# Expert-loop gate/up weight streaming: fetch sizes per turn, new load semaphores, and the matching waits of the tensor engine

A Trainium2 kernel in raw Bass, reviewed for correctness before it was run.

## The reference

~~~python
import math
import jax
import jax.numpy as jnp
from jax import lax
import numpy as np
D_MODEL = 1024
BATCH = 1
SEQ = 256
DEPTH = 1
A_HEADS = 8
A_HEAD_DIM = 64
A_WIDTH = A_HEADS * A_HEAD_DIM
DILATED_PATTERNS = ((128, 1), (512, 4), (2048, 16))
BAND_BLOCK = 128
B_HEADS = 4
QK_NOPE_DIM = 128
QK_ROPE_DIM = 64
QK_HEAD_DIM = QK_NOPE_DIM + QK_ROPE_DIM
V_HEAD_DIM = 128
Q_LORA_RANK = 256
KV_LORA_RANK = 256
B_WIDTH = B_HEADS * V_HEAD_DIM
ROPE_THETA = 10000.0
Q_BLOCK = 128
MIX_WIDTH = A_WIDTH + B_WIDTH
IN_PROJ_WIDTH = 3 * A_WIDTH + Q_LORA_RANK + KV_LORA_RANK + QK_ROPE_DIM
NUM_BUCKETS = 32
MAX_DISTANCE = 2048
N_EXPERTS = 32
TOP_K = 4
D_FF = D_MODEL
SWIGLU_LIMIT = 7.0
SWIGLU_ALPHA = 1.702
EXPERT_BLOCK = 256
RMS_EPS = 1e-6
kernel_name = 'hybrid_dilated_mla_moe_block'
def rms_norm(x, g):
    xf = x.astype(jnp.float32)
    y = xf * lax.rsqrt(jnp.mean(xf * xf, axis=-1, keepdims=True) + RMS_EPS)
    return (y * g.astype(jnp.float32)).astype(x.dtype)
def t5_bucket(dist):
    max_exact = NUM_BUCKETS // 2
    df = jnp.maximum(dist, 1).astype(jnp.float32)
    log_bucket = max_exact + (jnp.log(df / max_exact) / math.log(MAX_DISTANCE / max_exact)
                              * (NUM_BUCKETS - max_exact)).astype(jnp.int32)
    log_bucket = jnp.minimum(log_bucket, NUM_BUCKETS - 1)
    return jnp.where(dist < max_exact, dist, log_bucket)
def apply_rope(x, cos, sin):
    x1, x2 = jnp.split(x, 2, axis=-1)
    c = cos[None, :, None, :].astype(x.dtype)
    s = sin[None, :, None, :].astype(x.dtype)
    return jnp.concatenate([x1 * c - x2 * s, x1 * s + x2 * c], axis=-1)
def dilated_branch(q, k, v, rel_bias, window, dilation):
    b, s, h, dh = q.shape
    steps = window // dilation
    n = b * dilation
    length = s // dilation
    nb = -(-length // BAND_BLOCK)
    lp = nb * BAND_BLOCK
    def to_classes(t):
        return t.reshape(b, length, dilation, h, dh).transpose(0, 2, 1, 3, 4).reshape(n, length, h, dh)
    def band(t):
        tp = jnp.pad(to_classes(t), ((0, 0), (BAND_BLOCK, lp - length), (0, 0), (0, 0)))
        tp = tp.reshape(n, nb + 1, BAND_BLOCK, h, dh)
        return jnp.concatenate([tp[:, :-1], tp[:, 1:]], axis=2)
    qb = jnp.pad(to_classes(q), ((0, 0), (0, lp - length), (0, 0), (0, 0))).reshape(n, nb, BAND_BLOCK, h, dh)
    kb = band(k)
    vb = band(v)
    qi = jnp.arange(BAND_BLOCK)[:, None]
    kj = jnp.arange(2 * BAND_BLOCK)[None, :]
    back = qi - kj + BAND_BLOCK
    blk = jnp.arange(nb)[:, None, None]
    valid = (back >= 0) & (back <= steps) & (blk * BAND_BLOCK + kj >= BAND_BLOCK)
    bias = rel_bias[t5_bucket(jnp.maximum(back, 0) * dilation)].astype(jnp.float32).transpose(2, 0, 1)
    scores = jnp.einsum('nbqhd,nbkhd->nbhqk', qb, kb).astype(jnp.float32) * (dh ** -0.5) + bias
    scores = jnp.where(valid[None, :, None], scores, -jnp.inf)
    m = jnp.max(scores, axis=-1, keepdims=True)
    p = jnp.exp(scores - m)
    den = jnp.sum(p, axis=-1)
    out = jnp.einsum('nbhqk,nbkhd->nbqhd', p, vb.astype(jnp.float32)) / den.transpose(0, 1, 3, 2)[..., None]
    lse = (m[..., 0] + jnp.log(den)).transpose(0, 1, 3, 2)
    def from_classes(t):
        t = t.reshape((n, lp) + t.shape[3:])[:, :length]
        t = t.reshape((b, dilation, length) + t.shape[2:])
        return jnp.swapaxes(t, 1, 2).reshape((b, s) + t.shape[3:])
    return from_classes(out), from_classes(lse)
def dilated_attention(q, k, v, rel_bias):
    results = [dilated_branch(q, k, v, rel_bias, w, d) for (w, d) in DILATED_PATTERNS]
    outs = jnp.stack([r[0] for r in results])
    lses = jnp.stack([r[1] for r in results])
    weights = jax.nn.softmax(lses, axis=0)
    return jnp.einsum('pbsh,pbshd->bshd', weights, outs).astype(q.dtype)
def causal_block_attention(q, k, v, scale):
    b, s, h, dqk = q.shape
    nq = s // Q_BLOCK
    qb = q.reshape(b, nq, Q_BLOCK, h, dqk).transpose(1, 0, 2, 3, 4)
    kpos = jnp.arange(s)
    def one_block(args):
        i, qblk = args
        qpos = i * Q_BLOCK + jnp.arange(Q_BLOCK)
        sc = jnp.einsum('bqhd,bkhd->bhqk', qblk, k).astype(jnp.float32) * scale
        sc = jnp.where(kpos[None, :] <= qpos[:, None], sc, -jnp.inf)
        p = jax.nn.softmax(sc, axis=-1)
        return jnp.einsum('bhqk,bkhd->bqhd', p.astype(v.dtype), v)
    out = lax.map(one_block, (jnp.arange(nq, dtype=jnp.int32), qb))
    return out.transpose(1, 0, 2, 3, 4).reshape(b, s, h, v.shape[-1])
def routed_experts(h, router_w, router_b, w_gate_up, b_gate_up, w_down, b_down):
    t, d = h.shape
    logits = (h @ router_w).astype(jnp.float32) + router_b.astype(jnp.float32)
    top_val, top_idx = lax.top_k(logits, TOP_K)
    gates = jax.nn.softmax(top_val, axis=-1)
    n_assign = t * TOP_K
    flat_e = top_idx.reshape(-1)
    order = jnp.argsort(flat_e)
    sorted_e = flat_e[order]
    tok = (order // TOP_K).astype(jnp.int32)
    counts = jnp.bincount(flat_e, length=N_EXPERTS)
    padded = (counts + EXPERT_BLOCK - 1) // EXPERT_BLOCK * EXPERT_BLOCK
    pad_end = jnp.cumsum(padded)
    pad_start = pad_end - padded
    start = jnp.cumsum(counts) - counts
    dest = pad_start[sorted_e] + (jnp.arange(n_assign) - start[sorted_e])
    n_blocks = -(-n_assign // EXPERT_BLOCK) + N_EXPERTS
    n_slots = n_blocks * EXPERT_BLOCK
    slot_tok = jnp.zeros((n_slots,), jnp.int32).at[dest].set(tok)
    slot_gate = jnp.zeros((n_slots,), jnp.float32).at[dest].set(gates.reshape(-1)[order])
    block_expert = jnp.clip(jnp.searchsorted(pad_end, jnp.arange(n_blocks) * EXPERT_BLOCK, side='right'),
                            0, N_EXPERTS - 1).astype(jnp.int32)
    xs = h[slot_tok].reshape(n_blocks, EXPERT_BLOCK, d)
    def expert_block(args):
        xb, e = args
        gu = xb @ w_gate_up[e] + b_gate_up[e]
        gate = jnp.minimum(gu[:, :D_FF], SWIGLU_LIMIT)
        up = jnp.clip(gu[:, D_FF:], -SWIGLU_LIMIT, SWIGLU_LIMIT)
        glu = gate * jax.nn.sigmoid(SWIGLU_ALPHA * gate)
        return ((up + 1.0) * glu) @ w_down[e] + b_down[e]
    ys = lax.map(expert_block, (xs, block_expert)).reshape(n_slots, d)
    ys = ys * slot_gate[:, None].astype(ys.dtype)
    return jax.ops.segment_sum(ys, slot_tok, num_segments=t)
def setup_inputs(seed: int = 0) -> dict:
    key = jax.random.key(seed)
    ks = jax.random.split(key, 20)
    f32 = jnp.float32
    def nrm(k, shape, scale):
        return jax.random.normal(k, shape, f32) * scale
    def gain(k, shape):
        return 1.0 + 0.02 * jax.random.normal(k, shape, f32)
    L = DEPTH
    return {
        'x': nrm(ks[0], (BATCH, SEQ, D_MODEL), 1.0),
        'attn_norm_g': gain(ks[1], (L, D_MODEL)),
        'w_in': nrm(ks[2], (L, D_MODEL, IN_PROJ_WIDTH), D_MODEL ** -0.5),
        'a_q_norm_g': gain(ks[3], (L, A_HEAD_DIM)),
        'a_k_norm_g': gain(ks[4], (L, A_HEAD_DIM)),
        'rel_bias': nrm(ks[5], (NUM_BUCKETS, A_HEADS), 0.5),
        'q_a_norm_g': gain(ks[6], (L, Q_LORA_RANK)),
        'w_q_b': nrm(ks[7], (L, Q_LORA_RANK, B_HEADS * QK_HEAD_DIM), Q_LORA_RANK ** -0.5),
        'kv_a_norm_g': gain(ks[8], (L, KV_LORA_RANK)),
        'w_kv_b': nrm(ks[9], (L, KV_LORA_RANK, B_HEADS * (QK_NOPE_DIM + V_HEAD_DIM)), KV_LORA_RANK ** -0.5),
        'b_q_norm_g': gain(ks[10], (L, QK_HEAD_DIM)),
        'b_k_norm_g': gain(ks[11], (L, QK_HEAD_DIM)),
        'w_out': nrm(ks[12], (L, MIX_WIDTH, D_MODEL), MIX_WIDTH ** -0.5),
        'ffn_norm_g': gain(ks[13], (L, D_MODEL)),
        'router_w': nrm(ks[14], (L, D_MODEL, N_EXPERTS), D_MODEL ** -0.5),
        'router_b': nrm(ks[15], (L, N_EXPERTS), 0.01),
        'w_gate_up': nrm(ks[16], (L, N_EXPERTS, D_MODEL, 2 * D_FF), D_MODEL ** -0.5),
        'b_gate_up': nrm(ks[17], (L, N_EXPERTS, 2 * D_FF), 0.02),
        'w_down': nrm(ks[18], (L, N_EXPERTS, D_FF, D_MODEL), D_FF ** -0.5),
        'b_down': nrm(ks[19], (L, N_EXPERTS, D_MODEL), 0.02),
    }
def reference(x, attn_norm_g, w_in, a_q_norm_g, a_k_norm_g, rel_bias, q_a_norm_g, w_q_b,
              kv_a_norm_g, w_kv_b, b_q_norm_g, b_k_norm_g, w_out, ffn_norm_g, router_w,
              router_b, w_gate_up, b_gate_up, w_down, b_down):
    b, s, d = x.shape
    pos = jnp.arange(s, dtype=jnp.float32)
    inv_freq = ROPE_THETA ** (-jnp.arange(0, QK_ROPE_DIM, 2, dtype=jnp.float32) / QK_ROPE_DIM)
    ang = pos[:, None] * inv_freq[None, :]
    cos, sin = jnp.cos(ang), jnp.sin(ang)
    splits = [A_WIDTH, 2 * A_WIDTH, 3 * A_WIDTH, 3 * A_WIDTH + Q_LORA_RANK,
              3 * A_WIDTH + Q_LORA_RANK + KV_LORA_RANK]
    for layer in range(DEPTH):
        h = rms_norm(x, attn_norm_g[layer])
        proj = h @ w_in[layer]
        qa, ka, va, cq, ckv, kpe = jnp.split(proj, splits, axis=-1)
        qa = rms_norm(qa.reshape(b, s, A_HEADS, A_HEAD_DIM), a_q_norm_g[layer])
        ka = rms_norm(ka.reshape(b, s, A_HEADS, A_HEAD_DIM), a_k_norm_g[layer])
        va = va.reshape(b, s, A_HEADS, A_HEAD_DIM)
        out_a = dilated_attention(qa, ka, va, rel_bias).reshape(b, s, A_WIDTH)
        qb = (rms_norm(cq, q_a_norm_g[layer]) @ w_q_b[layer]).reshape(b, s, B_HEADS, QK_HEAD_DIM)
        kv = (rms_norm(ckv, kv_a_norm_g[layer]) @ w_kv_b[layer]).reshape(b, s, B_HEADS, QK_NOPE_DIM + V_HEAD_DIM)
        k_nope, vb = kv[..., :QK_NOPE_DIM], kv[..., QK_NOPE_DIM:]
        k_pe = jnp.broadcast_to(kpe[:, :, None, :], (b, s, B_HEADS, QK_ROPE_DIM))
        kb = jnp.concatenate([k_nope, k_pe], axis=-1)
        qb = rms_norm(qb, b_q_norm_g[layer])
        kb = rms_norm(kb, b_k_norm_g[layer])
        qb = jnp.concatenate([qb[..., :QK_NOPE_DIM], apply_rope(qb[..., QK_NOPE_DIM:], cos, sin)], axis=-1)
        kb = jnp.concatenate([kb[..., :QK_NOPE_DIM], apply_rope(kb[..., QK_NOPE_DIM:], cos, sin)], axis=-1)
        out_b = causal_block_attention(qb, kb, vb, QK_HEAD_DIM ** -0.5).reshape(b, s, B_WIDTH)
        x = x + jnp.concatenate([out_a, out_b], axis=-1) @ w_out[layer]
        h2 = rms_norm(x, ffn_norm_g[layer]).reshape(b * s, d)
        y = routed_experts(h2, router_w[layer], router_b[layer], w_gate_up[layer], b_gate_up[layer],
                           w_down[layer], b_down[layer])
        x = x + y.reshape(b, s, d)
    return x
_drawn_inputs = setup_inputs
def setup_inputs(seed=0):
    import zlib
    import numpy as np
    out = dict(_drawn_inputs(seed))
    spreads = {}
    factors = {'attn_norm_g': 3.108,
     'a_q_norm_g': 2.935,
     'a_k_norm_g': 6.662,
     'q_a_norm_g': 4.427,
     'b_q_norm_g': 3.984,
     'b_k_norm_g': 4.424,
     'b_gate_up': 5.194,
     'b_down': 21.341,
     'kv_a_norm_g': 3.209,
     'ffn_norm_g': 2.863,
     'router_b': 10.185}
    for name, (base, spread) in spreads.items():
        noise = np.random.default_rng([zlib.crc32(name.encode()), seed]).standard_normal(out[name].shape)
        drawn = base * np.exp(spread * noise) if base else spread * noise
        out[name] = jnp.asarray(drawn.astype(out[name].dtype))
    for name, factor in factors.items():
        out[name] = (out[name] * factor).astype(out[name].dtype)
    return out
~~~

## The kernel before

This version passed the check below.

Parts that the change does not touch are left out, as marked.

~~~python
from contextlib import ExitStack
import numpy as np
import concourse.bass as bass
from concourse import mybir
F32 = mybir.dt.float32
BF16 = mybir.dt.bfloat16
I32 = mybir.dt.int32
ALU = mybir.AluOpType
ACT = mybir.ActivationFunctionType
AX = mybir.AxisListType.X
P = 128
SEQ, D = 256, 1024
TT = SEQ // P
KD = D // P
HALF = 512
A_HEADS, A_DIM, A_WIDTH = 8, 64, 512
B_HEADS, NOPE, ROPE, V_DIM = 4, 128, 64, 128
QK_DIM = NOPE + ROPE
LORA = 256
C_COL = 3 * A_WIDTH
KPE_COL = C_COL + 2 * LORA
IN_W = KPE_COL + ROPE
EXPERTS, TOP_K, FF = 32, 4, 1024
LIMIT, ALPHA = 7.0, 1.702
EPS = 1e-6
BUCKETS, MAX_DIST = 32, 2048
NEG = -1e30
LOW = -3e38
SLOT = 64
MAX_MORE = 16
MORE = MAX_MORE + 2
SLOTS = EXPERTS + MORE
GAIN_DMAS = 9
NCHUNK, DCHUNK = 4, 2
def constants():
    eye = np.eye(P, dtype=np.float32)
    iota = np.tile(np.arange(1, 65, dtype=np.float32), (P, 1))
# ... lines 38 to 47 left out
    slot_expert = np.tile(np.arange(EXPERTS, dtype=np.float32), (P, 1))
    eye3 = np.tile(np.eye(EXPERTS, dtype=np.float32), (4, 1))
# ... lines 50 to 54 left out
    bucket = np.where(d < half, np.maximum(d, 0), np.minimum(log_b, BUCKETS - 1))
    count = sum(((d >= 0) & (d <= w) & (d % r == 0)).astype(np.float32) for w, r in ((128, 1), (512, 4), (2048, 16)))
    onehot = (bucket[None, :] == np.arange(BUCKETS)[:, None]).astype(np.float32)
    lnc = np.where(count > 0, np.log(np.maximum(count, 1)), NEG).astype(np.float32)
    c_rel = np.concatenate([onehot, np.tile(lnc, (BUCKETS, 1))], 1)
    return np.ascontiguousarray(c_all, np.float32), np.ascontiguousarray(c_rel, np.float32)
C_SMALL = P + 64 + EXPERTS
C_ALL_W = C_SMALL + 2 * P + TT * ROPE * 2 + 128 + 2 * P + 1 + EXPERTS
class Steps:
    def __init__(self, sem, names):
        self.sem, self.names, self.next = sem, list(names), 0
        assert len(set(self.names)) == len(self.names)
    def at(self, name):
        return self.names.index(name) + 1
    def done(self, name, instruction):
        assert self.names[self.next] == name, (self.names[self.next], name)
        self.next += 1
        instruction.then_inc(self.sem, 1)
def layer_kernel(nc, x, attn_norm_g, w_in, a_q_norm_g, a_k_norm_g, rel_bias, q_a_norm_g, w_q_b, kv_a_norm_g,
                 w_kv_b, b_q_norm_g, b_k_norm_g, w_out, ffn_norm_g, router_w, router_b, w_gate_up, b_gate_up,
                 w_down, b_down, c_all, c_rel, out):
    with ExitStack() as ctx:
        def sb(name, shape, dt=F32):
            return ctx.enter_context(nc.sbuf_tensor(name, shape, dt))
        def sem(name):
            return ctx.enter_context(nc.semaphore(name))
        ring = sb("ring", [P, 2 * KD * 2 * FF])
        dring = sb("dring", [P, 2 * KD * D])
        GU = [ring[:, b * KD * 2 * FF:(b + 1) * KD * 2 * FF].rearrange("p (k n) -> p k n", k=KD) for b in range(2)]
        DN = [dring[:, b * KD * D:(b + 1) * KD * D].rearrange("p (k n) -> p k n", k=KD) for b in range(2)]
# ... lines 85 to 101 left out
        dram_rev = nc.dram_tensor("dram_rev", (A_HEADS, 384), F32)
        dram_bias = nc.dram_tensor("dram_bias", (P, A_HEADS, 384), F32)
# ... lines 104 to 129 left out
        GROUPS = 4
        GROUP = KD * 2 * FF // GROUPS
        def chunks_of(g, chunks=NCHUNK, groups=GROUPS):
            return range(g * chunks // groups, (g + 1) * chunks // groups)
        def group(t, g):
            return t[:, g * GROUP:(g + 1) * GROUP].rearrange("p (k n) -> p k n", k=KD)
        w_k, w_q, w_v = (group(ring, g) for g in range(3))
        CE_W = IN_W - C_COL
        CE_HALF = CE_W // 2
        w_ce = ring[:, 3 * GROUP:3 * GROUP + KD * CE_W].rearrange("p (k n) -> p k n", k=KD)
        w_out_sb = [group(dring, g) for g in range(2)]
        T = ring[:, KD * 2 * FF:]
# ... lines 142 to 203 left out
        R = gu_flat
# ... lines 205 to 215 left out
        PAIR = 2 * SLOT
        y_out = ring[:, 0:2 * D].rearrange("p (t n) -> p t n", t=TT)
        bank = [ctx.enter_context(nc.psum_tensor(f"bank{i}", [P, HALF], F32)) for i in range(8)]
# ... lines 219 to 239 left out
        jobs += [("vA0", "act", "vA0"), ("vB0", "dve", "vB0")]
        jobs += [(f"P1{g}", "dve" if g % 2 else "act", f"P1{g}") for g in range(6)]
        jobs += [("vA1", "act", "vA1"), ("vB1", "dve", "vB1")]
        tail = {"oP00": 0, "oP01": 1, "hT00": 4, "oP10": 2, "hT01": 5, "oP11": 3, "lg0": 4, "hT10": 5, "rank0": 4, "lg1": 5, "hT11": 4, "rank1": 5}
        bank_at = [n % 8 for n in range(len(jobs))] + [(len(jobs) + n) % 8 for n in tail.values()]
        ps_gate, ps_up, ps_a, ps_b = (bank[(len(jobs) + n) % 8] for n in range(4, 8))
        jobs += [(n, "dve", n if n[:4] != "rank" else f"posr{n[4]}") for n in tail]
        tail_done = ("oP00", "oP01", "hT00", "oP10", "hT01", "oP11a", "lg0", "hT10", "rank0", "oP11", "hT11", "lg1", "rank1")
        job_at = {n: i for i, (n, _, _) in enumerate(jobs)}
        def bank_of(name):
            return bank[bank_at[job_at[name]]]
        y_acc = [[bank_of(f"oP{t}{h}") for h in range(2)] for t in range(TT)]
        pe_steps, dve_steps, act_steps, pool_steps = sem("pe_steps"), sem("dve_steps"), sem("act_steps"), sem("pool_steps")
        PE = Steps(pe_steps, list(first_done) + [n for n, _, _ in jobs[:-len(tail)] if n not in first_done] + list(tail_done) + ["cnt", "cum", "gateT", "table"])
        ACTS = Steps(act_steps,
# ... lines 255 to 263 left out
        DVE = Steps(dve_steps,
                    ["gA", "xT00", "xT01", "rx0", "rel", "xT10", "xT11", "rx1", "rc0", "gB", "ga", "gb", "cT0", "rc1", "cT1"]
                    + [f"{n}{t}" for t in range(2) for n in ("sumq", "rq", "sumk", "addk", "rk", "sumA", "rAq", "rAk", "nscale", "kpe", "kscale")]
                    + [f"{n}{t}" for t in range(2) for n in ("tnq", "taq")]
                    + [f"s0h{h}" for h in range(0, 4)] + ["max00"] + [f"s0h{h}" for h in range(4, 8)] + ["max01"]
                    + [f"s0h{h}" for h in range(8, 12)] + ["max02"]
                    + [f"s1h{h}" for h in range(0, 4)] + ["max10", "rden0"] + [f"s1h{h}" for h in range(4, 8)] + ["max11", "rden10"]
                    + [f"s1h{h}" for h in range(8, 12)] + ["max12", "rden11", "n12", "n13", "vB0", "rden12", "n14", "n15"]
                    + ["P11", "P13", "P15", "vB1"]
                    + ["low", "low4", "first0"]
                    + ["oP00", "y_seed00", "oP01", "hT00", "r20", "y_seed01", "oP10", "hT01", "y_seed10", "x_zero0", "x_zero1", "lg0"]
                    + [f"{n}0" for n in ("max8_", "top", "nm1_", "rep", "mask")]
                    + ["hT10", "posr0", "sel00", "oP11", "hT11", "r21", "lg1"]
                    + [f"{n}1" for n in ("max8_", "top", "nm1_", "rep", "mask")]
                    + ["posr1", "sel01", "y_seed11", "cnt", "x1", "x2", "x3"]
                    + [f"{n}{t}" for t in range(2) for n in ("gm", "gden", "grd", "gate")]
                    + ["cum", "td", "tge", "tlt", "tA", "tR", "tE"]
                    + ["table", "pairsum", "turns_fetch", "turns_less",
                       "slots_e", "main_e", "first_m", "first"])
        POOL = Steps(pool_steps,
                     ["half", "px0", "px1"]
                     + [f"{n}{t}" for t in range(2) for n in ("pc", "gk", "kc", "ks1", "ks2", "kadd")]
                     + [f"{n}{t}" for t in range(2) for n in ("gq", "qc", "qs1", "qs2", "qadd", "pq", "pk", "pa")]
                     + ["n00", "n01", "n02", "n10", "n11", "zero_y", "zero_G", "p20", "p21"])
        ld = {n: sem("ld_" + n) for n in ("x0", "x1", "g_attn", "gains", "ident", "const", "wCK0", "wCK1", "wCK2", "wCK4", "wCK6", "wQ", "wV", "lora", "rel", "small", "wout0", "wout1",
                                          "bias_a", "b_gu", "b_dn", "gain_pk")}
        st_rev, st_bias = sem("st_rev"), sem("st_bias")
        st_out = sem("st_out")
        gu_loaded = [[sem(f"gu_loaded{b}{c}") for c in range(NCHUNK)] for b in range(2)]
        dn_loaded = [sem(f"dn_loaded{b}") for b in range(2)]
        gu_used, dn_used = sem("gu_used"), sem("dn_used")
        select_steps, sel_ready, onehot_ready = sem("select_steps"), sem("sel_ready"), sem("onehot_ready")
        xet_done, xet_ready = sem("xet_done"), sem("xet_ready")
        gt_done, gt_ready = sem("gt_done"), sem("gt_ready")
        gate_ready, up_ready, upgate_ready = sem("gate_ready"), sem("up_ready"), sem("upgate_ready")
        sig_ready, h_ready = sem("sig_ready"), sem("h_ready")
        t_done, hT_ready = sem("t_done"), sem("hT_ready")
        y_ready, y_final, out_ready = sem("y_ready"), sem("y_final"), sem("out_ready")
        dn_last, y_last0, y_last1, out_dve = sem("dn_last"), sem("y_last0"), sem("y_last1"), sem("out_dve")
        dn_early = [sem(f"dn_early{n}") for n in range(3)]
        dn_end = [sem(f"dn_end{q}") for q in range(2)]
        SEL_OPS = 4
        def fill(t, c, n=1):
            return t[:, c * (KD // NCHUNK):(c + n) * (KD // NCHUNK), :]
        def gu_dram(e, c, n=1):
            w = w_gate_up[e] if isinstance(e, int) else w_gate_up[bass.ds(e, 1)].rearrange("a d f -> (a d) f")
            return w.rearrange("(p k) f -> p k f", k=KD)[:, c * (KD // NCHUNK):(c + n) * (KD // NCHUNK), :]
        def dn_dram(e, c):
            rows = FF // DCHUNK
            w = w_down[e] if isinstance(e, int) else w_down[bass.ds(e, 1)].rearrange("a d f -> (a d) f")
            return w[c * rows:(c + 1) * rows, :].rearrange("(p k) f -> p k f", p=P)
        def dn_whole(e):
            w = w_down[e] if isinstance(e, int) else w_down[bass.ds(e, 1)].rearrange("a d f -> (a d) f")
            return w.rearrange("(c p k) f -> p c k f", c=DCHUNK, p=P)
        def dn_fill(b, c):
            return DN[b][:, c * (KD // DCHUNK):(c + 1) * (KD // DCHUNK), :]
        SLABS = ((0, 1), (1, 1), (2, 2), (4, 2), (6, 2))
        block = ctx.enter_context(nc.Block())
        @block.sync
        def _(sp):
# ... lines 324 to 342 left out
            for g, done in ((3, "pE1"), (0, "pK1"), (1, "pQ1")):
                sp.wait_ge(pe_steps, PE.at(done))
                for c in chunks_of(g):
                    sp.dma_start(fill(GU[0], c), gu_dram(0, c)).then_inc(gu_loaded[0][c], 16)
            for g in range(GROUPS):
                if g == 0:
                    sp.wait_ge(dve_steps, DVE.at("max12"))
                if g == 2:
                    sp.wait_ge(pe_steps, PE.at("pV1"))
                    for c in chunks_of(2):
                        sp.dma_start(fill(GU[0], c), gu_dram(0, c)).then_inc(gu_loaded[0][c], 16)
                    sp.wait_ge(pe_steps, PE.at("vB1"))
                for c in chunks_of(g):
                    sp.dma_start(fill(GU[1], c), gu_dram(1, c)).then_inc(gu_loaded[1][c], 16)
            def first_down(b, c, q):
                k = slice(2 * q, 2 * q + 2)
                sp.dma_start(dn_fill(b, c)[:, k, :], dn_dram(b, c)[:, k, :]).then_inc(dn_loaded[b], 16)
            first_down(1, 0, 1)
            sp.wait_ge(pe_steps, PE.at("oP10"))
            first_down(0, 0, 0)
            first_down(0, 0, 1)
            sp.wait_ge(pe_steps, PE.at("oP11a"))
            first_down(0, 1, 0)
            sp.wait_ge(pe_steps, PE.at("oP11"))
            first_down(0, 1, 1)
            first_down(1, 1, 1)
            sp.wait_ge(pe_steps, PE.at("lg1"))
            first_down(1, 0, 0)
            sp.wait_ge(dve_steps, DVE.at("y_seed11"))
            first_down(1, 1, 0)
            def expert(slot):
                if isinstance(slot, int):
                    return slot
                return sp.value_load(slot_e[0:1, bass.ds(slot, 1)], min_val=0, max_val=EXPERTS - 1)
            def fetch_gate_up(i, b):
                e = expert(i * 2 + (b + 2))
                n = 1 if isinstance(i, int) else 2
                for c in range(0, NCHUNK, n):
                    sp.wait_ge(gu_used, i * (2 * NCHUNK) + (b * NCHUNK + c + n))
                    sp.dma_start(fill(GU[b], c, n), gu_dram(e, c, n)).then_inc(gu_loaded[b][c - c % 2], 16)
                return e
            def fetch(i):
                for b in range(2):
                    e = fetch_gate_up(i, b)
                    if isinstance(i, int):
                        for c in range(DCHUNK):
                            sp.wait_ge(dn_used, i * (2 * DCHUNK) + (b * DCHUNK + c + 1))
                            sp.dma_start(dn_fill(b, c), dn_dram(e, c)).then_inc(dn_loaded[b], 16)
                    else:
                        sp.wait_ge(dn_used, i * (2 * DCHUNK) + (b + 1) * DCHUNK)
                        sp.dma_start(DN[b].rearrange("p (c k) n -> p c k n", c=DCHUNK), dn_whole(e)).then_inc(dn_loaded[b], 16)
            def fetch_last(i):
                e = [fetch_gate_up(i, b) for b in range(2)]
                for n, (b, c) in enumerate(((0, 0), (0, 1), (1, 0))):
                    sp.wait_ge(dn_used, i * (2 * DCHUNK) + n + 1)
                    sp.dma_start(dn_fill(b, c), dn_dram(e[b], c)).then_inc(dn_early[n], 16)
                sp.wait_ge(dn_used, i * (2 * DCHUNK) + 2 * DCHUNK)
                for q in range(2):
                    k = 2 * q
                    sp.dma_start(dn_fill(1, 1)[:, k:k + 2, :], dn_dram(e[1], 1)[:, k:k + 2, :]).then_inc(dn_end[q], 16)
            fetch(0)
            sp.wait_ge(dve_steps, DVE.at("turns_less"))
            turns_fetch = sp.value_load(turns[0:1, 1:2], min_val=EXPERTS // 2 - 2, max_val=(EXPERTS + MAX_MORE) // 2 - 2)
            sp.wait_ge(dve_steps, DVE.at("main_e"))
            with sp.Fori(1, turns_fetch) as i:
                fetch(i)
            fetch_last(turns_fetch)
            for t in range(TT):
                for h in range(2):
                    sp.wait_ge(out_ready if h == 0 else out_dve, t + 1)
                    half = slice(h * HALF, (h + 1) * HALF)
                    sp.dma_start(out[0, t * P:(t + 1) * P, half], y_out[:, t, half]).then_inc(st_out, 16)
            sp.wait_ge(st_out, 16 * 2 * TT)
        @block.tensor
        def _(pe):
            def begin(name):
                n = job_at[name]
                last_here = [m for m in range(n) if bank_at[m] == bank_at[n]][-1:]
                for m in last_here:
                    _, engine, step = jobs[m]
                    if engine == "dve":
                        pe.wait_ge(dve_steps, DVE.at(step))
                    else:
                        pe.wait_ge(act_steps, ACTS.at(step))
                return bank_of(name)
            pe.wait_ge(ld["ident"], 16)
            pe.wait_ge(ld["g_attn"], 16)
            b = begin("gA")
            PE.done("gA", nc.tensor.transpose(b[:, 0:8], gr_a, ident[0:8, 0:8]))
            def turn_in(t):
                pe.wait_ge(ld[f"x{t}"], 16)
                for g in range(2):
                    b = begin(f"xT{t}{g}")
                    for j in range(4):
# ... lines 437 to 467 left out
            for k0, n in SLABS:
                slab(0, k0, n, banks)
                if k0 == 2:
                    b = begin("rel")
                    pe.wait_ge(ld["rel"], 32)
                    PE.done("rel", nc.tensor.matmul(b[0:A_HEADS, 0:384], rel_sb, rel_tab[:, 0:384], start=True, stop=True))
            turn_in(1)
            banks = {n: begin(n) for n in ("pC1", "pE1", "pK1")}
# ... lines 476 to 508 left out
            def scores(t, even, odd):
# ... lines 510 to 514 left out
                for pair in zip(*(heads_of[n][1] for n in (even, odd))):
                    outs = [banks[place_of[t, h][0]][:, place_of[t, h][1] * nk:(place_of[t, h][1] + 1) * nk] for h in pair]
                    if pair[0] < A_HEADS:
                        for n, h, o in zip((even, odd), pair, outs):
                            r = slice(64 * (h % 2), 64 * (h % 2) + 64)
                            last[n] = nc.tensor.matmul(o, qTa[r, h // 2, t * P:(t + 1) * P], kTa[r, h // 2, 0:nk], start=True, stop=True)
                    else:
                        for h, o in zip(pair, outs):
                            nc.tensor.matmul(o, qTn[:, h - A_HEADS, t * P:(t + 1) * P], kTn[:, h - A_HEADS, 0:nk], start=True, stop=False)
                        for n, h, o in zip((even, odd), pair, outs):
                            g = h - A_HEADS
                            r = slice(64 * (g % 2), 64 * (g % 2) + 64)
                            last[n] = nc.tensor.matmul(o, qTr[r, g // 2, t * P:(t + 1) * P], kTr[r, g // 2, 0:nk], start=False, stop=True)
                for n in (even, odd):
                    PE.done(n, last[n])
# ... lines 530 to 540 left out
            for h in range(8):
                pe.wait_ge(act_steps, ACTS.at(f"P0{h // 4}"))
                last = nc.tensor.matmul(b[64 * (h % 2):64 * (h % 2) + 64, (h // 2) * P:(h // 2 + 1) * P], value(h, 0),
                                        probT0[:, h * P:(h + 1) * P], start=True, stop=True)
            PE.done("vA0", last)
            b = begin("vB0")
            pe.wait_ge(act_steps, ACTS.at("P02"))
            for h in range(8, 12):
                last = nc.tensor.matmul(b[:, (h - 8) * P:(h - 7) * P], value(h, 0), probT0[:, h * P:(h + 1) * P], start=True, stop=True)
            PE.done("vB0", last)
            for g in range(6):
                if g < 2:
                    pe.wait_ge(pool_steps, POOL.at(f"n1{g}"))
                else:
                    pe.wait_ge(dve_steps, DVE.at(f"n1{g}"))
                turn(f"P1{g}", [prob[1][:, 2 * g + j // 2, (j % 2) * P:(j % 2 + 1) * P] for j in range(4)])
# ... lines 557 to 561 left out
            for j in range(4):
                if j % 2:
                    pe.wait_ge(dve_steps, DVE.at(f"P1{j}"))
                else:
                    pe.wait_ge(act_steps, ACTS.at(f"P1{j}"))
                for kt in range(2):
# ... lines 568 to 610 left out
            pe.wait_ge(dve_steps, DVE.at("mask0"))
            PE.done("rank0", nc.tensor.matmul(b[:, 0:EXPERTS], before, mask[:, 0, :], start=True, stop=True))
            PE.done("oP11", out_part(b_last, 1, 1, range(6, KD)))
            b_lg1 = begin("lg1")
            logits(1, range(0, 4), b_lg1)
            turn_x(1, 1)
            def gather(blocks=range(KD), tiles=range(TT), zeroed=False):
                for k in blocks:
                    o = (ps_a if k < KD // 2 else ps_b)[:, (k % 4) * PAIR:(k % 4 + 1) * PAIR]
                    for t in tiles:
                        last = nc.tensor.matmul(o, hn[:, t, k * P:(k + 1) * P], sel[:, t, :], start=t == 0 and not zeroed, stop=t == TT - 1,
                                                skip_group_check=zeroed)
                return last
            pe.wait_ge(dve_steps, DVE.at("sel00"))
            pe.wait_ge(act_steps, ACTS.at("hn0"))
            gather(range(0, 4), (0,), zeroed=True)
            PE.done("lg1", logits(1, range(4, KD), b_lg1))
            gather(range(4, KD), (0,), zeroed=True)
            b = begin("rank1")
            nc.tensor.matmul(b[:, 0:EXPERTS], ones, mask[:, 0, :], start=True, stop=False)
            pe.wait_ge(dve_steps, DVE.at("mask1"))
            PE.done("rank1", nc.tensor.matmul(b[:, 0:EXPERTS], before, mask[:, 1, :], start=False, stop=True))
            pe.wait_ge(dve_steps, DVE.at("sel01"))
            pe.wait_ge(act_steps, ACTS.at("hn1"))
            gather(range(0, 4), (1,), zeroed=True).then_inc(xet_done, 1)
            gather(range(4, KD), (1,), zeroed=True).then_inc(xet_done, 1)
            def scatter():
                for t in range(TT):
                    for h in range(2):
                        nc.tensor.matmul(y_acc[t][h][:, :], GT[:, t * P:(t + 1) * P], y_sb[:, h, :],
                                         start=False, stop=False, skip_group_check=True)
            def add_bias(b):
                for u, ps in enumerate((ps_gate, ps_up)):
                    for h in range(2):
                        rows = slice((2 * u + h) * EXPERTS, (2 * u + h + 1) * EXPERTS)
                        nc.tensor.matmul(ps[64 * h:64 * h + 64, :], onehot[rows, b, :], b_gu[rows, :], start=False, stop=False,
                                         tile_position=(rows.start, 64 * h))
            def gate_up(i, b, pieces):
                for c in pieces:
                    if isinstance(i, int):
                        pe.wait_ge(gu_loaded[b][c], 16)
                    elif c % 2 == 0:
                        pe.wait_ge(gu_loaded[b][c], (i + 2) * 16)
                    pe.wait_ge(xet_ready, i * 2 + (1 if c < NCHUNK // 2 else 2))
                    for k in range(c * KD // NCHUNK, (c + 1) * KD // NCHUNK):
                        for u, ps in enumerate((ps_gate, ps_up)):
                            for h in range(2):
                                last = nc.tensor.matmul(ps[64 * h:64 * h + 64, :], xeT[:, k, b * SLOT:(b + 1) * SLOT],
                                                        GU[b][:, k, u * FF + h * HALF:u * FF + (h + 1) * HALF],
                                                        start=k == 0, stop=k == KD - 1)
                    last.then_inc(gu_used, 1)
            def pair_of_experts(i, first):
                for b in range(2):
                    n = i * 2 + b
                    gate_up(i, b, range(0, 1))
                    if first and b == 0:
                        pe.wait_ge(xet_ready, 2)
                        nc.tensor.matmul(cnt_ps, mask[:, 0, :], ones[:, 0:1], start=True, stop=False)
                        PE.done("cnt", nc.tensor.matmul(cnt_ps, mask[:, 1, :], ones[:, 0:1], start=False, stop=True))
                    gate_up(i, b, range(1, 2))
                    pe.wait_ge(onehot_ready, n + 1)
                    add_bias(b)
                    if first and b == 0:
                        pe.wait_ge(dve_steps, DVE.at("x3"))
                        PE.done("cum", nc.tensor.matmul(cum_ps, before[0:EXPERTS, 0:EXPERTS], extra[0:EXPERTS, :], start=True, stop=True))
                    gate_up(i, b, range(2, 3))
                    if first and b == 0:
                        pe.wait_ge(dve_steps, DVE.at("gate1"))
                        for t in range(TT):
                            last = nc.tensor.transpose(gate_ps[:, t * P:(t + 1) * P], gate[:, t, :], ident)
                        PE.done("gateT", last)
                        pe.wait_ge(dve_steps, DVE.at("tE"))
                        PE.done("table", nc.tensor.matmul(table_ps, ones[0:EXPERTS, :], table_in, start=True, stop=True))
                    gate_up(i, b, range(3, 4))
                    if b == 0:
                        if first:
                            pe.wait_ge(dve_steps, DVE.at("table"))
                            pe.wait_ge(ld["b_dn"], 16)
                        pe.wait_ge(y_ready, n + 1)
                        scatter()
                        pe.wait_ge(sel_ready, i * 2 + 1)
                        for t in range(TT):
                            last = nc.tensor.transpose(ps_b[:, t * P:(t + 1) * P], selG[:, t, :], ident)
                        last.then_inc(gt_done, 1)
                    else:
                        pe.wait_ge(y_ready, n + 1)
                        pe.wait_ge(gt_ready, i + 1)
                        pe.wait_ge(sel_ready, i * 2 + 2)
                        gather(range(0, 4)).then_inc(xet_done, 1)
                        gather(range(4, KD)).then_inc(xet_done, 1)
                    pe.wait_ge(h_ready, n + 1)
                    for c in range(4):
                        last = nc.tensor.transpose(ps_gate[:, c * P:(c + 1) * P], g_sb[:, c * P:(c + 1) * P], ident)
                    last.then_inc(t_done, 1)
                    pe.wait_ge(hT_ready, n + 1)
                    if b == 1:
                        pe.wait_ge(xet_ready, i * 2 + 3)
                    pe.wait_ge(dn_loaded[b], 64 if isinstance(i, int) else (i + 5) * 16)
                    for c in range(DCHUNK):
                        for k in range(4):
                            o = k * P + c * SLOT
                            for h in range(2):
                                last = nc.tensor.matmul(ps_a[64 * h:64 * h + 64, :], hT[:, o:o + SLOT], DN[b][:, c * 4 + k, h * HALF:(h + 1) * HALF],
                                                        start=c == 0 and k == 0, stop=c == DCHUNK - 1 and k == 3)
                        last.then_inc(dn_used, 1)
            cnt_ps, cum_ps, table_ps = ps_b[0:EXPERTS, 0:1], ps_b[0:EXPERTS, 8:9], ps_b[:, 64:64 + 3 * MORE]
            gate_ps = ps_a[0:EXPERTS, 0:SEQ]
            pe.wait_ge(ld["b_gu"], 64)
            def last_pair(i):
                for b in range(2):
                    n = i * 2 + b
                    gate_up(i, b, range(0, 2))
                    pe.wait_ge(onehot_ready, n + 1)
                    add_bias(b)
                    gate_up(i, b, range(2, 4))
                    if b == 0:
                        pe.wait_ge(y_ready, n + 1)
                        scatter()
                        pe.wait_ge(sel_ready, i * 2 + 1)
                        for t in range(TT):
                            last = nc.tensor.transpose(ps_b[:, t * P:(t + 1) * P], selG[:, t, :], ident)
                        last.then_inc(gt_done, 1)
                    if b == 1:
                        down_last(i, 0, 0, ps_a, hT)
                    pe.wait_ge(h_ready, n + 1)
                    for c in range(4):
                        last = nc.tensor.transpose(ps_gate[:, c * P:(c + 1) * P], g_sb[:, c * P:(c + 1) * P], ident)
                    last.then_inc(t_done, 1)
                    if b == 0:
                        pe.wait_ge(hT_ready, n + 1)
                down_last(i, 0, 1, ps_a, hT).then_inc(dn_last, 1)
                pe.wait_ge(gt_ready, i + 1)
                pe.wait_ge(hT_ready, i * 2 + 2)
                down_last(i, 1, 0, ps_b, hT_last)
                down_last(i, 1, 1, ps_b, hT_last).then_inc(dn_last, 1)
            def down_last(i, b, c, ps, h_sb):
                if (b, c) != (1, DCHUNK - 1):
                    pe.wait_ge(dn_early[b * DCHUNK + c], 16)
                for k in range(4):
                    if (b, c) == (1, DCHUNK - 1) and k % 2 == 0:
                        pe.wait_ge(dn_end[k // 2], 16)
                    o = k * P + c * SLOT
                    for h in range(2):
                        last = nc.tensor.matmul(ps[64 * h:64 * h + 64, :], h_sb[:, o:o + SLOT], DN[b][:, c * 4 + k, h * HALF:(h + 1) * HALF],
                                                start=c == 0 and k == 0, stop=c == DCHUNK - 1 and k == 3)
                return last
            pair_of_experts(0, True)
            pe.wait_ge(dve_steps, DVE.at("turns_less"))
            turns_less = pe.value_load(turns[0:1, 0:1], min_val=EXPERTS // 2 - 1, max_val=(EXPERTS + MAX_MORE) // 2 - 1)
            with pe.Fori(1, turns_less) as i:
                pair_of_experts(i, False)
            last_pair(turns_less)
            for h, copied in ((0, y_last0), (1, y_last1)):
                pe.wait_ge(copied, 2)
                for t in range(TT):
                    nc.tensor.matmul(y_acc[t][h][:, :], GT[:, t * P:(t + 1) * P], y_sb[:, h, :],
                                     start=False, stop=True, skip_group_check=True).then_inc(y_final, 1)
        @block.scalar
        def _(act):
# ... lines 770 to 893 left out
            def pair_of_experts(i):
                for b in range(2):
# ... lines 896 to 900 left out
                    if b == 0:
                        act.wait_ge(gt_done, i + 1)
                        nc.scalar.activation(GT, ps_b[:, 0:SEQ], ACT.Copy).then_inc(gt_ready, 1)
                    act.wait_ge(dn_used, (n + 1) * DCHUNK)
                    for h in range(2):
                        last = nc.scalar.activation(y_sb[64 * b:64 * b + 64, h, :], ps_a[64 * h:64 * h + 64, :], ACT.Copy)
# ... lines 907 to 925 left out
            turns_less = act.value_load(turns[0:1, 0:1], min_val=EXPERTS // 2 - 1, max_val=(EXPERTS + MAX_MORE) // 2 - 1)
            with act.Fori(1, turns_less) as i:
                pair_of_experts(i)
            last_pair(turns_less)
        @block.vector
        def _(dve):
            V = nc.vector
# ... lines 933 to 1000 left out
            def masked(t, m):
                nk = (t + 1) * P
                for h in range(4 * m, 4 * m + 4):
                    n, j = place_of[t, h]
                    r = r_a[:, t, h:h + 1] if h < 8 else r_q[:, t, h - 8:h - 7]
                    add = bias_a[:, h, SEQ - nk:SEQ] if h < 8 else causal[:, SEQ - nk:SEQ]
                    DVE.done(f"s{t}h{h}", V.scalar_tensor_tensor(prob[t][:, h, :], ps(n)[:, j * nk:(j + 1) * nk], r, add, ALU.mult, ALU.add))
                own(f"s{t}h{4 * m + 3}")
                DVE.done(f"max{t}{m}", V.tensor_reduce(n_max[:, t, 4 * m:4 * m + 4], prob[t][:, 4 * m:4 * m + 4, :], AX, ALU.max, negate=True))
            def reciprocals(name, t, h0, n):
                dve.wait_ge(act_steps, ACTS.at(f"e{t}{h0 + n - 1}"))
# ... lines 1012 to 1104 left out
            E = EXPERTS
# ... lines 1106 to 1143 left out
            own("pairsum")
            DVE.done("turns_fetch", V.tensor_scalar(turns[0:1, 1:2], pairs[0:1], float(EXPERTS // 2 - 2), None, ALU.add))
            DVE.done("turns_less", V.tensor_scalar(turns[0:1, 0:1], pairs[0:1], float(EXPERTS // 2 - 1), None, ALU.add))
            DVE.done("slots_e", V.tensor_copy(slot_e[0:1, EXPERTS:SLOTS], table[0:1, 2 * MORE:3 * MORE]))
# ... lines 1148 to 1161 left out
            def hidden(n):
                dve.wait_ge(gu_used, (n + 1) * NCHUNK)
                V.tensor_scalar(g_sb, ps_gate[:, :], LIMIT, None, ALU.min).then_inc(gate_ready, 1)
                V.tensor_scalar(u_sb, ps_up[:, :], LIMIT, -LIMIT, ALU.min, ALU.max).then_inc(up_ready, 1)
# ... lines 1166 to 1172 left out
            def pair_of_experts(i):
                for b in range(2):
                    hidden(i * 2 + b)
                    if b == 0:
                        dve.wait_ge(select_steps, (i + 1) * SEL_OPS)
                        dve.wait_ge(gt_done, i + 1)
                        select()
                    else:
                        for m in take_tokens():
                            dve.wait_ge(xet_done, (i + 1) * 2 + m)
            own("first")
            pair_of_experts(0)
            turns_less = dve.value_load(turns[0:1, 0:1], min_val=EXPERTS // 2 - 1, max_val=(EXPERTS + MAX_MORE) // 2 - 1)
            with dve.Fori(1, turns_less) as i:
                pair_of_experts(i)
            for b in range(2):
# ... lines 1189 to 1196 left out
        def _(pool):
            G = nc.gpsimd
# ... lines 1199 to 1250 left out
            def slot_expert(n):
                if isinstance(n, int):
                    return n
                return pool.value_load(slot_e[0:1, bass.ds(n, 1)], min_val=0, max_val=EXPERTS - 1)
# ... lines 1255 to 1260 left out
            def pair_of_experts(i):
                for b in range(2):
                    select(b, i * 2 + (b + 2))
                for b in range(2):
                    e = slot_expert(i * 2 + (b + 2))
                    pool.wait_ge(gu_used, i * (2 * NCHUNK) + (b + 1) * NCHUNK)
                    G.tensor_copy(onehot[:, b, :], eye3[:, bass.ds(e, 1)].to_broadcast([P, SLOT])).then_inc(onehot_ready, 1)
            pool.wait_ge(dve_steps, DVE.at("first"))
            pair_of_experts(0)
            turns_less = pool.value_load(turns[0:1, 0:1], min_val=EXPERTS // 2 - 1, max_val=(EXPERTS + MAX_MORE) // 2 - 1)
            with pool.Fori(1, turns_less) as i:
                pool.wait_ge(sel_ready, i * 2 + 1)
                pair_of_experts(i)
_INS = ['x', 'attn_norm_g', 'w_in', 'a_q_norm_g', 'a_k_norm_g', 'rel_bias', 'q_a_norm_g', 'w_q_b', 'kv_a_norm_g', 'w_kv_b',
        'b_q_norm_g', 'b_k_norm_g', 'w_out', 'ffn_norm_g', 'router_w', 'router_b', 'w_gate_up', 'b_gate_up', 'w_down', 'b_down']
def kernel(**inputs):
    import numpy as _np
    import concourse.bacc as _bacc
    from concourse import mybir as _mybir
    from concourse.bass_utils import run_bass_kernel_spmd as _run
    nc = _bacc.Bacc("TRN2", target_bir_lowering=False, num_devices=1, dynamic_dma_scratch_size=1024)
    c_all, c_rel = constants()
    arrays, args = {}, []
    for name, a in [(n, inputs[n]) for n in _INS] + [("c_all", c_all), ("c_rel", c_rel)]:
        a = _np.ascontiguousarray(a)
        arrays[f"in_{name}_dram"] = a
        args.append(nc.dram_tensor(f"in_{name}_dram", a.shape, _mybir.dt.from_np(a.dtype), kind="ExternalInput").ap())
    args.append(nc.dram_tensor("out_0_dram", (1, SEQ, D), _mybir.dt.float32, kind="ExternalOutput").ap())
# ... lines 1289 to 1295 left out
~~~

## The change

The change reshapes how gate/up weights are refilled. The first refill is cut into finer pieces so that it starts as soon as one row block is free. The second refill stays in halves, and every later turn but the last fetches a whole expert in one large DMA. Each buffer gets a `gu_whole` semaphore for the steady turns, so the tensor engine waits once per expert, and the last turn gets its own `gu_last` semaphores so its halves can be consumed separately.

~~~diff
--- before.py
+++ after.py
@@ -290,9 +290,11 @@
         st_rev, st_bias = sem("st_rev"), sem("st_bias")
         st_out = sem("st_out")
         gu_loaded = [[sem(f"gu_loaded{b}{c}") for c in range(NCHUNK)] for b in range(2)]
         dn_loaded = [sem(f"dn_loaded{b}") for b in range(2)]
-        gu_used, dn_used = sem("gu_used"), sem("dn_used")
+        gu_whole = [sem(f"gu_whole{b}") for b in range(2)]
+        gu_last = [[sem(f"gu_last{b}{c}") for c in range(NCHUNK // 2)] for b in range(2)]
+        gu_used, dn_used, gu_first = sem("gu_used"), sem("dn_used"), sem("gu_first")
         select_steps, sel_ready, onehot_ready = sem("select_steps"), sem("sel_ready"), sem("onehot_ready")
         xet_done, xet_ready = sem("xet_done"), sem("xet_ready")
         gt_done, gt_ready = sem("gt_done"), sem("gt_ready")
         gate_ready, up_ready, upgate_ready = sem("gate_ready"), sem("up_ready"), sem("upgate_ready")
@@ -375,25 +377,33 @@
                     return slot
                 return sp.value_load(slot_e[0:1, bass.ds(slot, 1)], min_val=0, max_val=EXPERTS - 1)
             def fetch_gate_up(i, b):
                 e = expert(i * 2 + (b + 2))
-                n = 1 if isinstance(i, int) else 2
-                for c in range(0, NCHUNK, n):
+                n = i + 1 if isinstance(i, int) else NCHUNK
+                if n == 1:
+                    for k, used, count in ((0, gu_first, b + 1), (1, gu_used, b * NCHUNK + 1), (2, gu_used, b * NCHUNK + 2), (3, gu_used, b * NCHUNK + 2)):
+                        sp.wait_ge(used, count)
+                        sp.dma_start(GU[b][:, k:k + 1, :], gu_dram(e, 0, 2)[:, k:k + 1, :]).then_inc(gu_whole[b], 16)
+                for c in range(2 if n == 1 else 0, NCHUNK, n):
                     sp.wait_ge(gu_used, i * (2 * NCHUNK) + (b * NCHUNK + c + n))
-                    sp.dma_start(fill(GU[b], c, n), gu_dram(e, c, n)).then_inc(gu_loaded[b][c - c % 2], 16)
+                    sp.dma_start(fill(GU[b], c, n), gu_dram(e, c, n)).then_inc(gu_whole[b], 16)
                 return e
             def fetch(i):
                 for b in range(2):
                     e = fetch_gate_up(i, b)
-                    if isinstance(i, int):
+                    if isinstance(i, int) and i == 0:
                         for c in range(DCHUNK):
                             sp.wait_ge(dn_used, i * (2 * DCHUNK) + (b * DCHUNK + c + 1))
                             sp.dma_start(dn_fill(b, c), dn_dram(e, c)).then_inc(dn_loaded[b], 16)
                     else:
                         sp.wait_ge(dn_used, i * (2 * DCHUNK) + (b + 1) * DCHUNK)
                         sp.dma_start(DN[b].rearrange("p (c k) n -> p c k n", c=DCHUNK), dn_whole(e)).then_inc(dn_loaded[b], 16)
             def fetch_last(i):
-                e = [fetch_gate_up(i, b) for b in range(2)]
+                e = [expert(i * 2 + (b + 2)) for b in range(2)]
+                for b in range(2):
+                    for c in range(0, NCHUNK, 2):
+                        sp.wait_ge(gu_used, i * (2 * NCHUNK) + (b * NCHUNK + c + 2))
+                        sp.dma_start(fill(GU[b], c, 2), gu_dram(e[b], c, 2)).then_inc(gu_last[b][c // 2], 16)
                 for n, (b, c) in enumerate(((0, 0), (0, 1), (1, 0))):
                     sp.wait_ge(dn_used, i * (2 * DCHUNK) + n + 1)
                     sp.dma_start(dn_fill(b, c), dn_dram(e[b], c)).then_inc(dn_early[n], 16)
                 sp.wait_ge(dn_used, i * (2 * DCHUNK) + 2 * DCHUNK)
@@ -403,9 +413,10 @@
             fetch(0)
             sp.wait_ge(dve_steps, DVE.at("turns_less"))
             turns_fetch = sp.value_load(turns[0:1, 1:2], min_val=EXPERTS // 2 - 2, max_val=(EXPERTS + MAX_MORE) // 2 - 2)
             sp.wait_ge(dve_steps, DVE.at("main_e"))
-            with sp.Fori(1, turns_fetch) as i:
+            fetch(1)
+            with sp.Fori(2, turns_fetch) as i:
                 fetch(i)
             fetch_last(turns_fetch)
             for t in range(TT):
                 for h in range(2):
@@ -644,21 +655,26 @@
                     for h in range(2):
                         rows = slice((2 * u + h) * EXPERTS, (2 * u + h + 1) * EXPERTS)
                         nc.tensor.matmul(ps[64 * h:64 * h + 64, :], onehot[rows, b, :], b_gu[rows, :], start=False, stop=False,
                                          tile_position=(rows.start, 64 * h))
-            def gate_up(i, b, pieces):
+            def gate_up(i, b, pieces, last_turn=False):
                 for c in pieces:
                     if isinstance(i, int):
                         pe.wait_ge(gu_loaded[b][c], 16)
-                    elif c % 2 == 0:
-                        pe.wait_ge(gu_loaded[b][c], (i + 2) * 16)
+                    elif last_turn:
+                        if c % 2 == 0:
+                            pe.wait_ge(gu_last[b][c // 2], 16)
+                    elif c == 0:
+                        pe.wait_ge(gu_whole[b], (i + 5) * 16)
                     pe.wait_ge(xet_ready, i * 2 + (1 if c < NCHUNK // 2 else 2))
                     for k in range(c * KD // NCHUNK, (c + 1) * KD // NCHUNK):
                         for u, ps in enumerate((ps_gate, ps_up)):
                             for h in range(2):
                                 last = nc.tensor.matmul(ps[64 * h:64 * h + 64, :], xeT[:, k, b * SLOT:(b + 1) * SLOT],
                                                         GU[b][:, k, u * FF + h * HALF:u * FF + (h + 1) * HALF],
                                                         start=k == 0, stop=k == KD - 1)
+                        if isinstance(i, int) and k == 0:
+                            last.then_inc(gu_first, 1)
                     last.then_inc(gu_used, 1)
             def pair_of_experts(i, first):
                 for b in range(2):
                     n = i * 2 + b
@@ -718,12 +734,12 @@
             pe.wait_ge(ld["b_gu"], 64)
             def last_pair(i):
                 for b in range(2):
                     n = i * 2 + b
-                    gate_up(i, b, range(0, 2))
+                    gate_up(i, b, range(0, 2), True)
                     pe.wait_ge(onehot_ready, n + 1)
                     add_bias(b)
-                    gate_up(i, b, range(2, 4))
+                    gate_up(i, b, range(2, 4), True)
                     if b == 0:
                         pe.wait_ge(y_ready, n + 1)
                         scatter()
                         pe.wait_ge(sel_ready, i * 2 + 1)
~~~

## The check

The check is the build for the chip, then a run in the instruction-level simulator with its race detector on. The run must end, and the outputs must be finite and agree with the reference within bounds. The ways it can end:

A. it passes
B. a data race: two accesses to the same memory (SBUF, PSUM or DRAM) that nothing orders, a PSUM bank conflict among them
C. a semaphore race: a wait that different increments can meet, or an increment or clear that is not ordered with a wait and can change what the wait sees
D. deadlock or hang: instructions wait on each other for ever, whether the build finds the cycle, the simulator stops, or the run times out
E. NaN or inf turns up in an output or on the way
F. wrong values: finite, but they differ from the reference by more than the check allows
G. a read of memory that was never written or still holds another tile's data, or an access out of bounds
H. the build refuses the kernel: no space, an operand or instruction that the hardware rules do not allow, or a check of the builder such as low-precision accumulation
I. the chip stops the program with an error

## The review, before the run

The highest risk is the count of `gu_whole[b]` against the PE wait, because three refill shapes now feed one linear formula.

**Increments on `gu_whole[b]`, per buffer**
- `fetch(0)`: `n = 1`. The four `k` pieces add 64, and `range(2, 4, 1)` adds two more DMAs, so the total is 96.
- `fetch(1)`: `n = i + 1 = 2`, so `range(0, 4, 2)` issues two DMAs. The total is 128.
- `fetch(i)` inside `sp.Fori(2, turns_fetch)`: `n = NCHUNK`, one DMA each. Totals are 144, 160 and so on.

**Waits**: `pe.wait_ge(gu_whole[b], (i + 5) * 16)`, once at `c == 0`.
- Turn 1 needs 96 and waits for 96, which is exact.
- Turn 2 is fed by `fetch(1)`. It needs 128 but waits for 112.
- Turn 3 is fed by `fetch(2)`. It needs 144 but waits for 128, which `fetch(1)` alone already supplies.

From turn 2 on, the wait is one DMA short. In turn 2 the two halves are on the same semaphore and both may be in flight. SP waits only on `gu_used` before each, and nothing orders the completion of one before the other. The Trainium skill's page "DMA: Bandwidth & Descriptors" says a DMA's 16 increments arrive from engines that finish independently. It also says completion is not FIFO per issuing engine. So 112 can be met by the `c == 0` half, by the `c == 2` half, or by a mix of both. That is an ambiguous wait.

The consequence is also a memory hazard. PE goes on to read `GU[b][:, 4:8, :]` with no further wait, while the second half may still be landing. In turn 3 the whole-buffer DMA of `fetch(2)` has no wait at all guarding PE's reads. The required sequence 96, 128, 144 is not linear in `i`, so no single constant in place of 5 would serve.

`dn_loaded` does fit the same formula. The first fills give 64, `fetch(0)` adds 32, and `fetch(1)` now takes the whole-buffer branch and adds 16. That gives 96, 112, 128, which matches `(i + 5) * 16`.

**Checked and found safe**
- `gu_first`: PE increments it at `k == 0` only for integer `i`, once per `b`. SP waits for `b + 1`. The `last` that later increments `gu_used` is the `k == 1` matmul, so the two increments sit on different instructions.
- Overwrite order in the first refill: row 1 waits for chunk 0 (`b * NCHUNK + 1`), rows 2 and 3 wait for chunk 1, and chunks 2 and 3 wait for counts `b * NCHUNK + 3` and `b * NCHUNK + 4`.
- Overwrite order later: the whole fetch waits for `i * 8 + b * 4 + 4`, which is all four chunks of that expert. The halves wait for `c + 2`.
- `gu_last[b][c // 2]`: one DMA per semaphore, each waited at 16 by `last_pair`. No count is shared.
- `gu_loaded[b][c]`: now receives only the initial fill, and turn 0 waits for 16.
- Slices: `gu_dram(e, 0, 2)` covers rows 0 to 3, so `[:, k:k + 1, :]` is in range. `fill(GU[b], 0, 4)` is the whole buffer.
- Expert index: integer slots 4 and 5 in `fetch(1)` are used directly as experts, as slots 2 and 3 already were. This takes `slot_e` to hold the identity for the first 32 slots.
- Loop bounds: `turns_fetch` is at least 14, so starting at 2 is fine.
- Semaphore budget: seven more of the 256 on the core, of which some are reserved.
- Deadlock: every SP wait in `fetch_gate_up` is on PE progress that needs no later load. The faulty wait is too low, so it cannot hang.
- Numerics and PSUM use are untouched.

The least trustworthy place is `pe.wait_ge(gu_whole[b], (i + 5) * 16)` together with the two DMAs of `fetch(1)`. The first thing to go wrong is the turn-2 wait for 112, which two unordered DMA increments can satisfy. A detector that looks only at memory would instead name the read of rows 4 to 7 of `GU[0]` against the second half's write. Wrong values could follow on a chip.

Chances: A 2%, B 31%, C 58%, D 1%, E 1%, F 5%, G 1%, H 1%, I 0%.

Forecast: C.

## The result

The version failed with a semaphore race.

~~~text
SemaphoreRace: PE (I-2359) waits for semaphore $139 gu_whole0 >= 112, which can be met by SP (I-147) (incremented it to 112) and also by SP (I-149) (incremented it to 128): on hardware the wait may pass after either.
~~~

## The repair

A later version passed the same check. Against the failing version:

~~~diff
--- before.py
+++ after.py
@@ -372,31 +372,31 @@
             first_down(1, 0, 0)
             sp.wait_ge(dve_steps, DVE.at("y_seed11"))
             first_down(1, 1, 0)
             def expert(slot):
                 if isinstance(slot, int):
                     return slot
                 return sp.value_load(slot_e[0:1, bass.ds(slot, 1)], min_val=0, max_val=EXPERTS - 1)
             def fetch_gate_up(i, b):
                 e = expert(i * 2 + (b + 2))
-                n = i + 1 if isinstance(i, int) else NCHUNK
+                n = 1 if isinstance(i, int) else NCHUNK
                 if n == 1:
-                    for k, used, count in ((0, gu_first, b + 1), (1, gu_used, b * NCHUNK + 1), (2, gu_used, b * NCHUNK + 2), (3, gu_used, b * NCHUNK + 2)):
+                    for k, used, count in ((0, gu_first, b + 1), (1, gu_used, b * NCHUNK + 1)):
                         sp.wait_ge(used, count)
-                        sp.dma_start(GU[b][:, k:k + 1, :], gu_dram(e, 0, 2)[:, k:k + 1, :]).then_inc(gu_whole[b], 16)
-                for c in range(2 if n == 1 else 0, NCHUNK, n):
+                        sp.dma_start(GU[b][:, k:k + 1, :], gu_dram(e, 0)[:, k:k + 1, :]).then_inc(gu_whole[b], 16)
+                for c in range(1 if n == 1 else 0, NCHUNK, n):
                     sp.wait_ge(gu_used, i * (2 * NCHUNK) + (b * NCHUNK + c + n))
                     sp.dma_start(fill(GU[b], c, n), gu_dram(e, c, n)).then_inc(gu_whole[b], 16)
                 return e
             def fetch(i):
                 for b in range(2):
                     e = fetch_gate_up(i, b)
-                    if isinstance(i, int) and i == 0:
+                    if isinstance(i, int):
                         for c in range(DCHUNK):
                             sp.wait_ge(dn_used, i * (2 * DCHUNK) + (b * DCHUNK + c + 1))
                             sp.dma_start(dn_fill(b, c), dn_dram(e, c)).then_inc(dn_loaded[b], 16)
                     else:
                         sp.wait_ge(dn_used, i * (2 * DCHUNK) + (b + 1) * DCHUNK)
                         sp.dma_start(DN[b].rearrange("p (c k) n -> p c k n", c=DCHUNK), dn_whole(e)).then_inc(dn_loaded[b], 16)
             def fetch_last(i):
                 e = [expert(i * 2 + (b + 2)) for b in range(2)]
                 for b in range(2):
@@ -408,20 +408,19 @@
                     sp.dma_start(dn_fill(b, c), dn_dram(e[b], c)).then_inc(dn_early[n], 16)
                 sp.wait_ge(dn_used, i * (2 * DCHUNK) + 2 * DCHUNK)
                 for q in range(2):
                     k = 2 * q
                     sp.dma_start(dn_fill(1, 1)[:, k:k + 2, :], dn_dram(e[1], 1)[:, k:k + 2, :]).then_inc(dn_end[q], 16)
             fetch(0)
             sp.wait_ge(dve_steps, DVE.at("turns_less"))
             turns_fetch = sp.value_load(turns[0:1, 1:2], min_val=EXPERTS // 2 - 2, max_val=(EXPERTS + MAX_MORE) // 2 - 2)
             sp.wait_ge(dve_steps, DVE.at("main_e"))
-            fetch(1)
-            with sp.Fori(2, turns_fetch) as i:
+            with sp.Fori(1, turns_fetch) as i:
                 fetch(i)
             fetch_last(turns_fetch)
             for t in range(TT):
                 for h in range(2):
                     sp.wait_ge(out_ready if h == 0 else out_dve, t + 1)
                     half = slice(h * HALF, (h + 1) * HALF)
                     sp.dma_start(out[0, t * P:(t + 1) * P, half], y_out[:, t, half]).then_inc(st_out, 16)
             sp.wait_ge(st_out, 16 * 2 * TT)
         @block.tensor
@@ -658,19 +657,19 @@
                                          tile_position=(rows.start, 64 * h))
             def gate_up(i, b, pieces, last_turn=False):
                 for c in pieces:
                     if isinstance(i, int):
                         pe.wait_ge(gu_loaded[b][c], 16)
                     elif last_turn:
                         if c % 2 == 0:
                             pe.wait_ge(gu_last[b][c // 2], 16)
                     elif c == 0:
-                        pe.wait_ge(gu_whole[b], (i + 5) * 16)
+                        pe.wait_ge(gu_whole[b], (i + 4) * 16)
                     pe.wait_ge(xet_ready, i * 2 + (1 if c < NCHUNK // 2 else 2))
                     for k in range(c * KD // NCHUNK, (c + 1) * KD // NCHUNK):
                         for u, ps in enumerate((ps_gate, ps_up)):
                             for h in range(2):
                                 last = nc.tensor.matmul(ps[64 * h:64 * h + 64, :], xeT[:, k, b * SLOT:(b + 1) * SLOT],
                                                         GU[b][:, k, u * FF + h * HALF:u * FF + (h + 1) * HALF],
                                                         start=k == 0, stop=k == KD - 1)
                         if isinstance(i, int) and k == 0:
                             last.then_inc(gu_first, 1)
~~~

## Which parts matter

Each of these was run through the same check:

- only the part of the repair at lines 381 to 386 (from `n = i + 1 if isinstance(i, int) else NCHUNK`) of the failing version: failed with a data race ("RaceCondition: Single-core race (core 0) / WRITE(ring) without proper synchronization with prior op WRITE(ring) that updates gu_whole0 to 16, but this WRITE only waited on gu_whole0 >= 0. Both are SDMA packets (numbered per (queue, engine) ring, over the whole run, in the order their producers registered them): prior is packets on HWDGE queue of SP (qSPDynamicHW) engines 0,1,2,3,4,5,6,7,8,9,10,11,12,13,14,15 (#40 on engine 0); current is packets on HWDGE queue of SP (qSPDynamicHW) engines 0,1,2,3,4,5,6,7,8,9,10,11,12,13,14,15 (#54 on engine 0): same ring")
- only the part of the repair at lines 393 to 393 (from `if isinstance(i, int) and i == 0:`) of the failing version: failed with a semaphore race, as before
- only the part of the repair at lines 417 to 418 (from `fetch(1)`) of the failing version: passed the check
- only the part of the repair at lines 667 to 667 (from `pe.wait_ge(gu_whole[b], (i + 5) * 16)`) of the failing version: failed with a semaphore race, as before

## Why

**The fault.** The failing version feeds one linear wait from three refill shapes. PE waits once per expert with `pe.wait_ge(gu_whole[b], (i + 5) * 16)`, which grows by one DMA per turn. The fetches add, per buffer:

- `fetch(0)`: four single-row pieces plus chunks 2 and 3. That is six DMAs and a total of 96.
- `fetch(1)`: `n = i + 1 if isinstance(i, int) else NCHUNK` gives 2, so `range(0, 4, 2)` issues two DMAs. The totals are 112 and then 128.
- each `fetch(i)` of `sp.Fori(2, turns_fetch)`: one DMA, giving 144 and so on.

Turn 1 waits for 96, and 96 is the whole of `fetch(0)`. No increment of `fetch(1)` can mix in, because its first DMA on buffer 0 waits for `gu_used` 10, which PE reaches only after passing that wait.

Turn 2 waits for (2 + 5) * 16 = 112 but needs both halves of `fetch(1)`, which is 128. SP issues the second half after `gu_used` 12 without waiting for the first half to complete, so both can be in flight on one semaphore.

The tool reports this state: `gu_whole0 >= 112` "can be met by SP (I-147) (incremented it to 112) and also by SP (I-149) (incremented it to 128)". By the totals, these two instructions are the halves of `fetch(1)` for buffer 0.

The same shortfall continues. Turn 3 waits for 128, which `fetch(1)` alone supplies, although its data comes from `fetch(2)`, which raises the count to 144. The printed message says nothing about that.

**What cures it.** The part runs decide. Changing only lines 417 to 418, which drops `fetch(1)` and starts the loop at 1, passed. Turn 1's refill then goes through the register branch as one whole-buffer DMA. The totals become 96, 112, 128 and so on, which equal (i + 5) * 16 on every turn that waits on `gu_whole`. Each increment from 112 on is one DMA, issued only after PE has consumed the previous fill. This is a cure, since the count PE waits for now means that the whole buffer has landed. It also closes the short wait of turn 3.

**What does not cure it.**

- Line 393 alone failed with a semaphore race. It concerns `dn_loaded` and leaves the two halves of `fetch(1)` on `gu_whole`. Taken alone it also gives `fetch(1)` two DMAs on `dn_loaded[b]`, a total of 128 against turn 2's wait for 112. With `fetch(1)` gone, `fetch(0)` is the only call with an integer, so the two forms of the condition mean the same.
- Line 667 alone failed with a semaphore race. With six DMAs still in `fetch(0)`, turn 1 would wait for 80 out of 96.
- Lines 381 to 386 alone failed with a data race on `ring`. With `n = 1` for every integer, `fetch(1)` takes the piecewise branch, whose counts (`b + 1`, `b * NCHUNK + 1`) have no term in `i` and were already met in turn 0. Its first piece can therefore rewrite row 0 while the first piece of `fetch(0)`, the one that brings `gu_whole0` to 16, is not known to have landed.

Lines 381 to 386 and 667 belong together as a change of granularity. Five DMAs in `fetch(0)` make 80, and (i + 4) * 16 starts at 80. Taking 381 to 386 with 417 to 418 but without 667 would leave turn 1 waiting for 96 when only 80 can arrive, while the next fetch waits on turn 1: a hang (not run).

**Not settled.** The messages of the two part runs marked "as before" are not printed, so which wait each one named is unknown. Whether the failing version would also have given wrong values is not shown.

## On a chip

The fault could do harm on a chip: once 112 is reached, PE reads all eight row blocks of `GU[b]` with no further wait on their load while half of the buffer may still be landing, and in turn 3 nothing makes it wait for the gate/up fill of `fetch(2)` before reading it. This rests on the code and on the Trainium skill's page "DMA: Bandwidth & Descriptors", which says that increments of two in-flight DMAs on one semaphore can fill a count before the earlier one has landed. No run on a chip is shown.

## The review in hindsight

The review was right in letter and cause. The deciding step was tabulating increments per refill shape against the wait: "Turn 2 is fed by `fetch(1)`. It needs 128 but waits for 112." It then checked whether SP orders the two halves by completion, found only `gu_used` waits, and so reached an ambiguous wait and not merely a low count. The tool named the same semaphore, the same 112 and the same pair of increments.

Its remark that "no single constant in place of 5 would serve" holds for the code as it stood: the needed sequence 96, 128, 144 is not linear in `i`. The passing part run agrees from the other side, because it keeps the 5 and removes the two-DMA turn.

The `dn_loaded` line, 96, 112, 128, was also correct, and the tool named `gu_whole0`. The part run on line 393 alone does not test that line, since with `fetch(1)` kept it changes the `dn_loaded` totals to 96 and 128. No real flaw shows in the steps that mattered.

## What to carry to other kernels

When a wait is a linear formula in the loop index, list the semaphore total after every trip, peeled trips included, and compare it with the formula; a peeled trip that issues a different number of DMAs shifts every later total. When several DMAs share a semaphore, check each wait against the total of all that may be in flight, since the Trainium skill's page "DMA: Bandwidth & Descriptors" says that a later DMA's early increments can fill the count before an earlier one has landed. When a helper is reused for another peeled trip, check that each of its wait counts carries the trip index: in one part run above, counts without it gave a write-write race.
